# A change to a kernel

A Trainium2 kernel in Tile. Each change is traced through the code before it is run; then its result is given, and at the end why.

## The inputs

From the reference program:

~~~python
D_MODEL = 1024
BATCH = 1
SEQ = 256
DEPTH = 1
MEM_LEN = 256
POOL_WIDTH = D_MODEL // 2
POOL_WINDOWS = (2, 4, 8, 16)
POOL_GROUP = POOL_WIDTH // len(POOL_WINDOWS)
ATTN_WIDTH = D_MODEL - POOL_WIDTH
ATTN_HEAD_DIM = 64
ATTN_HEADS = ATTN_WIDTH // ATTN_HEAD_DIM
IN_WIDTH = POOL_WIDTH + 3 * ATTN_WIDTH
MOBA_BLOCK = 256
MOBA_TOPK = 3
Q_CHUNK = 16
XATTN_HEADS = 4
XATTN_HEAD_DIM = D_MODEL // XATTN_HEADS
D_FF = -(-8 * D_MODEL // (3 * 256)) * 256
DEEPNORM_ALPHA = (2.0 * DEPTH) ** 0.25
DEEPNORM_BETA = (8.0 * DEPTH) ** -0.25
LN_EPS = 1e-5
kernel_name = "hymba_pool_moba_deepnorm_layer"
_drawn_inputs = setup_inputs
def setup_inputs(seed: int = 0) -> dict:
    key = jax.random.key(seed)
    ks = jax.random.split(key, 20)
    f32 = jnp.float32
    nrm = lambda k, shape, s: jax.random.normal(k, shape, f32) * s
    L, D = DEPTH, D_MODEL
    return {
        "x": nrm(ks[0], (BATCH, SEQ, D), 1.0),
        "mem": nrm(ks[1], (BATCH, MEM_LEN, D), 1.0),
        "w_in": nrm(ks[2], (L, D, IN_WIDTH), D ** -0.5),
        "w_pool": nrm(ks[3], (L, len(POOL_WINDOWS), POOL_GROUP, POOL_GROUP), POOL_GROUP ** -0.5),
        "pool_scale": 1.0 + nrm(ks[4], (L, POOL_WIDTH), 0.02),
        "w_out": nrm(ks[5], (L, D, D), D ** -0.5 * DEEPNORM_BETA),
        "ln1_g": 1.0 + nrm(ks[6], (L, D), 0.02),
        "ln1_b": nrm(ks[7], (L, D), 0.02),
        "w_xq": nrm(ks[8], (L, D, D), D ** -0.5),
        "w_xkv": nrm(ks[9], (L, D, 2 * D), D ** -0.5),
        "w_xo": nrm(ks[10], (L, D, D), D ** -0.5 * DEEPNORM_BETA),
        "ln2_g": 1.0 + nrm(ks[11], (L, D), 0.02),
        "ln2_b": nrm(ks[12], (L, D), 0.02),
        "w_gate": nrm(ks[13], (L, D, D_FF), D ** -0.5),
        "w_up": nrm(ks[14], (L, D, D_FF), D ** -0.5),
        "w_down": nrm(ks[15], (L, D_FF, D), D_FF ** -0.5 * DEEPNORM_BETA),
        "ln3_g": 1.0 + nrm(ks[16], (L, D), 0.02),
        "ln3_b": nrm(ks[17], (L, D), 0.02),
    }
def setup_inputs(seed=0):
    import zlib
    import numpy as np
    out = dict(_drawn_inputs(seed))
    spreads = {}
    factors = {'pool_scale': 8.0,
     'ln1_b': 2.761,
     'ln2_g': 2.728,
     'ln2_b': 2.769,
     'ln3_g': 2.861,
     'ln3_b': 2.874}
    for name, (base, spread) in spreads.items():
        noise = np.random.default_rng([zlib.crc32(name.encode()), seed]).standard_normal(out[name].shape)
        drawn = base * np.exp(spread * noise) if base else spread * noise
        out[name] = __import__('jax').numpy.asarray(drawn.astype(out[name].dtype))
    for name, factor in factors.items():
        out[name] = (out[name] * factor).astype(out[name].dtype)
    return out
~~~

## The kernel

This version passes the check below. Parts that the changes do not touch are left out, as marked.

~~~python
from contextlib import ExitStack
import concourse.bass as bass
import concourse.tile as tile
from concourse import mybir
from concourse.masks import make_identity
from concourse._compat import with_exitstack
F32 = mybir.dt.float32
F32R = mybir.dt.float32r
AF = mybir.ActivationFunctionType
OP = mybir.AluOpType
AX = mybir.AxisListType
P = 128
D = 1024
S = 256
T = S // P
KD = D // P
CW = 256
HD = 64
XH = 4
DFF = 2816
FB = DFF // P
NFC = DFF // CW
WINDOWS = (2, 4, 8, 16)
PADW = 16
ALPHA = 2.0 ** 0.25
EPS = 1e-5
NEG = -3.0e38
RAW_BUFS, W_BUFS, LATE_BUFS = 7, 8, 1
A8_BUFS = 11
PR_BUFS = 6
BUSY = 7
MIXED = (2, 0)
CROSSED = (0,)
SINGLE = (2, 3, 6, 7)
DOWN = (1, 2, 3, 4, 5, 6, 7, 8, 10, 0, 9)
SUMMED = DOWN[:-2]
LAST = DOWN[-2:]
ALL = slice(None)
CUT = 640
def r32(t):
    return t.bitcast(F32)
class Stream:
    def __init__(self, nc, raw_pool, pool):
        self.nc, self.raw_pool, self.pool = nc, raw_pool, pool
        self.fourth, self.held_raw = {}, {}
        self.src, self.raws, self.tiles, self.homes = [], [], [], []
        self.loads, self.splits = {}, {}
        self.used, self.held = 0, True
        self.pace, self.asked = 1, 0
        self.cuts, self.casts = {}, {}
        self.homes_of, self.slots = {"ring": pool}, [[-1, "ring"] for _ in range(W_BUFS)]
        self.ahead, self.unsplit, self.apart = W_BUFS, [], False
    def add(self, src, parts=2):
        n = src.shape[1] // parts
        first = len(self.src)
        self.src += [src[:, i * n:(i + 1) * n, :] for i in range(parts)]
        return range(first, len(self.src))
    def add_fourth(self, src, of):
        number = len(self.src)
        self.src.append(src)
        self.fourth[number] = of
        self.held_raw[of] = number
        return number
    def before(self, number, load):
        self.loads.setdefault(number, []).append(load)
    def before_split(self, number, split):
        self.splits.setdefault(number, []).append(split)
    def fetch(self, upto, queue):
        while len(self.raws) < min(upto, len(self.src)):
# ... lines 70 to 75 left out
            else:
                raw = self.raw_pool.tile(self.shape(i), F32, tag="raw", name=f"w{i}r")
            if i in self.fourth:
                queue.dma_start(raw[:, 1:2, :], src)
            else:
                for s, q in self.cuts.get(i, [(slice(None), queue)]):
                    q.dma_start(raw[:, :, s], src[:, :, s])
            self.raws.append(raw)
    def shape(self, i):
        if i in self.fourth:
            i = self.fourth[i]
        return list(self.src[i].shape)
    def widen(self, kind, pool):
        self.homes_of[kind] = pool
        self.slots.append([-1, kind])
        self.ahead += 1
    def fetch_ahead(self):
        while len(self.raws) < len(self.src):
            i, done = len(self.raws), self.whole()
            waiting = [j for j in range(len(self.homes), i)
                       if self.held_raw.get(j, j) >= done]
            if len(waiting) >= RAW_BUFS:
                break
            self.fetch(i + 1, self.nc.sync)
    def narrow(self, kind):
        self.slots = [slot for slot in self.slots if slot[1] != kind]
        self.ahead -= 1
    def whole(self):
        return self.unsplit[0][0] if self.unsplit else len(self.tiles)
    def cast(self):
        nc, i = self.nc, len(self.tiles)
        for split in self.splits.pop(i, []):
            split()
        self.fetch(i + 1, nc.sync)
        raw = self.raws[i]
        slot = min(self.slots)
        slot[0], kind = i, slot[1]
        tags = [{"tag": "pair", "bufs": 3}] * 2 if kind == "spare" else [{"tag": "hi"}, {"tag": "lo"}]
        if kind == "last":
            _, n, width = shape = self.shape(i)
            both = self.homes_of[kind].tile([P, 2 * n, width], F32R, name=f"w{i}b", tag="a8")
            hi, lo = both[:, :n], both[:, n:]
        else:
            hi, lo = (self.homes_of[kind].tile(self.shape(i), F32R, name=f"w{i}{part}", **tag)
                      for part, tag in zip("hl", tags))
        for group in self.casts.get(i, [[slice(None)]]):
            for s in group:
                nc.scalar.copy(hi[:, :, s], raw[:, :, s])
            if i + 1 in self.fourth:
                self.fetch(i + 2, nc.sync)
                nxt = self.raws[i + 1]
                nc.vector.tensor_add(nxt[:, 0], self.raws[self.fourth[i + 1]][:, 0], nxt[:, 1])
            self.unsplit.append((i, hi, lo, slice(group[0].start, group[-1].stop)))
            if not self.apart:
                self.low()
        self.tiles.append((hi, lo))
        self.fetch_ahead()
    def low(self):
        if self.unsplit:
            i, hi, lo, s = self.unsplit.pop(0)
            self.nc.vector.tensor_sub(lo[:, :, s], self.raws[i][:, :, s], r32(hi[:, :, s]))
            self.fetch_ahead()
    def prepare(self, upto):
        while len(self.tiles) < min(upto, len(self.src)):
            self.cast()
        while self.whole() < min(upto, len(self.src)):
            self.low()
    def more(self, n=1):
        for _ in range(n):
            if len(self.tiles) < min(self.used + self.ahead, len(self.src)):
                self.cast()
    def next(self):
        if not self.held:
            self.prepare(min(self.used + self.ahead, len(self.tiles) + 1))
    def get(self, numbers, k):
        n = self.src[numbers[0]].shape[1]
        self.prepare(numbers[k // n] + 1)
        self.asked += 1
        if not self.held and self.asked % self.pace == 0:
            self.prepare(min(self.used + self.ahead, len(self.tiles) + 1))
        return self.parts_of(numbers, k)
    def parts_of(self, numbers, k):
        n = self.src[numbers[0]].shape[1]
        hi, lo = self.tiles[numbers[k // n]]
        return hi[:, k % n, :], lo[:, k % n, :]
    def rows(self, numbers):
        return sum(self.src[i].shape[1] for i in numbers)
    def done(self, numbers, k):
        n = self.src[numbers[0]].shape[1]
        if k % n == n - 1:
            self.used += 1
# ... lines 167 to 170 left out
):
    nc = tc.nc
    cp = ctx.enter_context(tc.tile_pool(name="const", bufs=1))
    dram = ctx.enter_context(tc.tile_pool(name="dram", bufs=1, space=bass.MemoryType.DRAM))
    rp = ctx.enter_context(tc.tile_pool(name="raw", bufs=RAW_BUFS, side="right"))
    wp = ctx.enter_context(tc.tile_pool(name="weights", bufs=W_BUFS))
    ap = ctx.enter_context(tc.tile_pool(name="acts", bufs=A8_BUFS))
    sp = ctx.enter_context(tc.tile_pool(name="small", bufs=3))
    pa = ctx.enter_context(tc.tile_pool(name="pacc", bufs=4, space=bass.MemoryType.PSUM))
    pb = ctx.enter_context(tc.tile_pool(name="pmisc", bufs=4, space=bass.MemoryType.PSUM))
    ctx.enter_context(tc.manual_schedule())
    early = ctx.enter_context(ExitStack())
    ep = early.enter_context(tc.tile_pool(name="early", bufs=1))
    def a8(name, dt=F32):
        return ap.tile([P, KD, S], dt, tag="a8", name=name)
    def bank(name):
        return pb.tile([P, 512], F32, tag="b", name=name)
    def accbank(name):
        return pa.tile([P, 512], F32, tag="acc", name=name)
    ws = Stream(nc, rp, wp)
    def cols(w, c):
        return ws.add(w[c])
    def rows(w, k0, c0, nk=1, width=D):
        return ws.add(w[k0 * P:(k0 + nk) * P, c0:c0 + width].rearrange("(k p) n -> p k n", p=P), 1)
    def block(w, at, shape):
        j, n = shape
        return w[at:at + P * j * n].rearrange("(p j n) -> p j n", p=P, j=j)
    c_qk = []
    for k in range(KD):
        if k < 3:
            first = [ws.add(block(w_qkv, (2 * k + j) * P * 512, (1, 512)), 1)[0] for j in range(2)]
            c_qk.append(range(first[0], first[1] + 1))
        else:
            c_qk.append(ws.add(block(w_qkv, k * P * 1024, (2, 512)), 1))
    c_v = [ws.add(block(w_qkv, (KD + i) * P * 1024, (2, 512)), 1) for i in range(KD // 2)]
    ws.cuts[0] = [(slice(0, 256), nc.scalar), (slice(256, 512), nc.scalar)]
    ws.casts[0] = [[slice(0, 128), slice(128, 256)], [slice(256, 512)]]
    c_u = [cols(w_u, c) for c in range(2)]
    c_xk = [cols(w_xk, c) for c in range(4)]
    mix_z = dram.tile([P, 2, len(MIXED), 512], F32, name="mix_z")
    mix_w = dram.tile([P, len(MIXED), 512], F32, name="mix_w")
# ... lines 212 to 216 left out
    for j in range(len(MIXED)):
        c_mix[j]["w"] = ws.add_fourth(mix_w[:, j:j + 1, :], c_mix[j]["y"])
    c_one = [rows(w_out, k, 0) for k in SINGLE]
    c_xv = [rows(w_xkv, k, D) for k in range(KD)]
    c_xq = [cols(w_xq, c) for c in range(4)]
    xo_z = dram.tile([P, 2, len(CROSSED), 512], F32, name="xo_z")
    xo_w = dram.tile([P, len(CROSSED), 512], F32, name="xo_w")
    c_xo = [{}]
    c_xo[0]["y"] = ws.add(w_xs[:, 0:2, 0, :], 1)[0]
    c_xo[0]["z"] = ws.add(xo_z[:, :, 0, :], 1)[0]
    c_xo[0]["o"] = ws.add(w_xs[:, 3, :, :], 1)[0]
    c_xo[0]["w"] = ws.add_fourth(xo_w[:, 0:1, :], c_xo[0]["y"])
    c_xone = [rows(w_xo, k, 0) for k in range(2 * len(CROSSED), KD)]
    c_gu = [ws.add(w_gu[c], 4) for c in range(NFC)]
    sum_z = dram.tile([P, 2, len(SUMMED), 512], F32, name="sum_z")
    sum_w = dram.tile([P, len(SUMMED), 512], F32, name="sum_w")
    c_dn = {}
    for j, c in enumerate(SUMMED):
        add = {"y": lambda: ws.add(w_sum[:, 0:2, j, :], 1)[0],
               "o": lambda: ws.add(w_sum[:, 3, j:min(j + 2, len(SUMMED)), :], 1)[0],
               "w": lambda: ws.add_fourth(sum_w[:, j:j + 1, :], c_dn[c]["y"]),
               "z": lambda: ws.add(sum_z[:, :, j, :], 1)[0]}
        c_dn[c] = {}
        for what in "ozyw" if c == SUMMED[-1] else "yowz" if j % 2 == 0 else "ywz":
            c_dn[c][what] = add[what]()
    for c in LAST:
        c_dn[c] = [ws.add(w_down[k * P:(k + 1) * P, :].rearrange("(k p) n -> p k n", p=P), 1)[0]
                   for k in (2 * c, 2 * c + 1)]
    xt = ap.tile([P, T, D], F32, tag="a8", name="xt")
    class Both:
        def __init__(self, name):
            self.tiles = [ap.tile([P, KD // 2, 2, S], F32R, tag="a8", name=f"{name}{i}") for i in range(2)]
        def parts(self, k, n, ts=ALL):
            t, j = self.tiles[k // 4], k % 4
            return t[:, j:j + n, 0, ts], t[:, j:j + n, 1, ts]
        def pair(self, k, ts=ALL):
            t, j = self.tiles[k // 4], k % 4
            return t[:, j, 0, ts], t[:, j, 1, ts]
        def both(self, k):
            return self.tiles[k // 4][:, k % 4].rearrange("p a s -> p (a s)")
    xT, mT = Both("xT"), Both("mT")
    def load_x():
        for t in range(T):
            nc.sync.dma_start(xt[:, t, :], x[t * P:(t + 1) * P, :])
    xr = a8("xr")
    home = [ap.tile([P, 4, 512], F32, tag="a8", name=f"wr{i}") for i in range(2)]
    ws.homes = [home[0][:, n:n + 1, :] for n in range(4)]
    ws.homes += [home[1][:, 0:1, :], home[1][:, 1:2, :], home[1][:, 2:4, :]]
    def load_xt(k, n=2):
        nc.sync.dma_start(xr[:, k:k + n, :], block(x_t, k * P * S, (n, S)))
    def split_xt(k, n=2):
        split(*xT.parts(k, n), xr[:, k:k + n, :])
    mr = []
    def load_mem():
        mr.append(a8("mr"))
        nc.sync.dma_start(mr[0], mem_t)
    def split_mem(k):
        split(*mT.parts(k, 4), mr[0][:, k:k + 4, :])
    pool_w = ep.tile([P, 4 * P + 4], F32, name="pool_w")
    psc = pool_w[:, 4 * P:]
    def load_pool():
        nc.sync.dma_start(pool_w, w_pool)
    gb, gbs = {}, {}
    def load_norm(tag, i, v):
        def load():
            if i not in gbs:
                gbs[i] = ap.tile([P, 2, D], F32, tag="a8", name=f"gb{i}")
            gb[tag, i] = gbs[i][:, "gb".index(tag), :]
            nc.sync.dma_start(gb[tag, i], v[None, :].to_broadcast([P, D]))
        return load
    ws.before(c_v[3][0], load_mem)
    for i in c_gu[1][:2]:
        ws.cuts[i] = [(slice(0, 256), nc.sync), (slice(256, 512), nc.sync)]
    ws.before(c_xk[1][0], load_pool)
    ws.before(c_mix[0]["y"], load_x)
    def begin_mix():
        nc.sync.dma_start(mix_z, w_mix[:, 1:3])
        nc.sync.dma_start(mix_w, w_mix[:, 1])
    def load_first():
        gbs[1] = ap.tile([P, 2, D], F32, tag="a8", name="gb1")
        nc.sync.dma_start(gbs[1], ln1[None, :, :].to_broadcast([P, 2, D]))
        gb["g", 1], gb["b", 1] = (gbs[1][:, i, :] for i in range(2))
    ws.before(c_xk[1][1], begin_mix)
    def begin_cross():
        nc.sync.dma_start(xo_z, w_xs[:, 1:3])
        nc.sync.dma_start(xo_w, w_xs[:, 1])
    turned = cp.tile([P, 2, KD], F32, name="turned")
# ... lines 304 to 310 left out
    THIRD = len(SUMMED) // 3
    def begin_sums(i):
        js = slice(i * THIRD, (i + 1) * THIRD)
        nc.sync.dma_start(sum_z[:, :, js], w_sum[:, 1:3, js])
    def begin_second(i):
        js = slice(i * THIRD, (i + 1) * THIRD)
        nc.sync.dma_start(sum_w[:, js], w_sum[:, 1, js])
    for i, c in enumerate((1, 2, 8)):
        ws.before(c_gu[c][0], lambda i=i: begin_sums(i))
        ws.before(c_gu[c][2], lambda i=i: begin_second(i))
    def add_to(dst, src):
        nc.gpsimd.dma_start(dst, src, accum_op=OP.add, max_dma_last_dim=8192)
    def add_quarters(i):
        js = slice(i * THIRD, (i + 1) * THIRD)
        add_to(sum_z[:, :, js], w_sum[:, 2:4, js])
        add_to(sum_w[:, js], sum_z[:, 1, js])
    ident = cp.tile([P, P], F32, name="ident")
    nc.vector.memset(ident, 0.0)
    make_identity(nc, ident, nomemset=True)
    ident_r = cp.tile([P, P], F32R, name="ident_r")
    nc.vector.tensor_copy(ident_r, ident)
    tri = ep.tile([P, S], F32, name="tri")
# ... lines 333 to 337 left out
    cnt = ep.tile([P, PADW], F32, name="cnt")
    nc.gpsimd.iota(cnt, pattern=[[1, PADW]], base=1, channel_multiplier=0,
                   allow_small_or_imprecise_dtypes=True)
    mhalf = cp.tile([P, 96], F32, name="mhalf")[:, 0:1]
    nc.vector.memset(mhalf, -0.5)
    upad = ep.tile([P, 4, PADW + S], F32, name="upad")
    nc.vector.memset(upad[:, :, :PADW], 0.0)
    fac = ep.tile([P, 4, PADW], F32, name="fac")
    def three(ps, w, y, start, stop, part=False):
        (wa, wb), (ya, yb) = w, y
        nc.tensor.matmul(ps, wa, ya, start=start, stop=False, skip_group_check=part)
        nc.tensor.matmul(ps, wa, yb, start=False, stop=False, skip_group_check=part)
        nc.tensor.matmul(ps, wb, ya, start=False, stop=stop, skip_group_check=part)
    def pair(hl, *ix):
        return hl[0][ix], hl[1][ix]
    def proj_both(pss, numbers, yT, group=KD):
        for k0 in range(0, KD, group):
# ... lines 355 to 360 left out
            for k in range(k0, k0 + group):
# ... lines 362 to 368 left out
                yield
    def proj_n(pss, numbers, yT, last=True):
        for k in range(KD):
            for t, ps in pss.items():
                three(ps, yT.pair(k, slice(t * P, (t + 1) * P)), ws.get(numbers, k), k == 0, k == KD - 1)
            if last:
                ws.done(numbers, k)
            yield
    def proj_rows(acc, chunks, get, pieces, first, last, free, again=False):
        last_k = sum(ws.rows(numbers) for numbers in chunks) - 1
        k0 = 0
        for numbers in chunks:
            nk = ws.rows(numbers)
            for t in sorted({piece[0] for piece in pieces}):
                for j in range(nk):
                    k = k0 + j
                    y = pair(get(k), ALL, slice(t * P, (t + 1) * P))
                    hi, lo = ws.get(numbers, j)
                    for piece in pieces:
                        if piece[0] == t:
                            s = slice(*piece[1:])
                            three(acc[piece], y, (hi[:, s], lo[:, s]), first and k == 0, last and k == last_k,
                                  again)
                    if free and t == pieces[-1][0]:
                        ws.done(numbers, j)
                    yield
            k0 += nk
    def run(gen, n=None):
        while n is None or n > 0:
            if next(gen, gen) is gen:
                return False
            n = None if n is None else n - 1
        return True
    def split(h, l, ps):
        nc.scalar.copy(h, ps)
        nc.vector.tensor_sub(l, ps, r32(h))
    def split_scaled(h, l, ps, scale):
        nc.scalar.mul(h, ps, scale)
        nc.vector.scalar_tensor_tensor(l, ps, scale, r32(h), op0=OP.mult, op1=OP.subtract)
    def transpose_tok(dst, tok, t, k0):
        ps = bank("tp")
        for k in range(4):
            nc.tensor.transpose(ps[:, k * P:(k + 1) * P], tok[:, (k0 + k) * P:(k0 + k + 1) * P], ident)
        ts = slice(t * P, (t + 1) * P)
        split(*dst.parts(k0, 4, ts), ps.rearrange("p (k t) -> p k t", k=4))
    def transpose_unit(dst, tok, t, k0):
        ps = bank("tp")
        for k in range(4):
            nc.tensor.transpose(ps[:, k * P:(k + 1) * P], tok[:, (k0 + k) * P:(k0 + k + 1) * P], ident)
        y = sp.tile([P, 4, P], F32, name="turn", tag="pr", bufs=PR_BUFS)
        for k in range(4):
            nc.scalar.activation(y[:, k, :], ps[:, k * P:(k + 1) * P], AF.Identity,
                                 bias=turned[:, 1, k0 + k:k0 + k + 1], scale=turned[:, 0, k0 + k:k0 + k + 1])
        hi, lo = dst.parts(k0, 4, slice(t * P, (t + 1) * P))
        nc.scalar.copy(hi, y)
        yield
        nc.vector.tensor_sub(lo, y, r32(hi))
    qkT = a8("qkT")
    qT, kT = qkT[:, 0:4, :], qkT[:, 4:8, :]
    def keep_busy(n):
        ps = bank("busy")
        spark = nc.const_aps.tensor(0.0, [P, P], F32)
        for _ in range(n):
            nc.tensor.matmul(ps[:, :P], spark, spark, start=True, stop=True)
    qk = [(accbank if i < 4 else bank)(f"pqk{i}") for i in range(8)]
    def keep_qk(i):
        dst, ps = qkT[:, i, :], qk[i]
        if i < 4:
            nc.scalar.mul(dst, ps[:, S:], HD ** -0.5)
            nc.vector.scalar_tensor_tensor(dst, ps[:, :S], HD ** -0.5, dst, op0=OP.mult, op1=OP.add)
        else:
            nc.scalar.copy(dst, ps[:, S:])
            nc.vector.tensor_add(dst, ps[:, :S], dst)
    def product_qk(k):
        x_hi, x_lo = xT.pair(k)
        first, last = k == 0, k == KD - 1
        def part(i):
            hl = ws.parts_of(c_qk[k], i // 4)
            return [w[:, i % 4 * P:(i % 4 + 1) * P] for w in hl]
        def high(i):
            nc.tensor.matmul(qk[i], part(i)[0], xT.both(k), start=first, stop=False, skip_group_check=True)
        def low(i):
            nc.tensor.matmul(qk[i][:, S:], part(i)[1], x_hi, start=False, stop=last, skip_group_check=True)
        def apart(two):
            for y, at in ((x_hi, slice(0, S)), (x_lo, slice(S, 2 * S))):
                for i in two:
                    nc.tensor.matmul(qk[i][:, at], part(i)[0], y, start=y is x_hi, stop=False, skip_group_check=True)
# ... lines 456 to 481 left out
        ws.before_split(c_qk[k][0], lambda k=k: split_xt(k))
# ... lines 483 to 499 left out
    ws.held = False
    for k in range(KD):
        ws.held = k >= 6
        product_qk(k)
    ws.held = False
    def exps(dst, src, mx, sign=1.0):
        sm = sp.tile([P, 2], F32, name="sm", bufs=6)
        for j in range(2):
            nc.scalar.activation(dst[:, j, :], src[:, j, :], AF.Exp, bias=mx[:, j:j + 1], scale=sign,
                                 accum_out=sm[:, j:j + 1])
        return sm
    def scaled(dst, sm):
        nc.vector.reciprocal(sm, sm)
        for j in range(2):
            nc.vector.tensor_scalar(dst[:, j, :], dst[:, j, :], sm[:, j:j + 1], None, op0=OP.mult)
    def negmax(src):
        mx = sp.tile([P, 2], F32, name="mx", bufs=6)
        nc.vector.tensor_reduce(mx, src, op=OP.max, axis=AX.X, negate=True)
        return mx
    probs = {}
    def scores(hq, t):
# ... lines 521 to 529 left out
        for j in range(2):
            pr = sp.tile([P, 2, S], F32, name="pr", bufs=PR_BUFS)[:, :, :w]
            mx = sp.tile([P, 2], F32, name="mx", bufs=6)
# ... lines 533 to 537 left out
        for pr, sm in todo:
            scaled(pr, sm)
    cT = ap.tile([P, 2, 4, S], F32R, tag="a8", name="cT")
    forms = ap.tile([P, len(MIXED), 8, P], F32, tag="a8", name="forms")
    pts, mixed = {}, {}
    def home_of(k):
        if k in SINGLE:
            return cT[:, 0, SINGLE.index(k), :], cT[:, 1, SINGLE.index(k), :]
        i, f = MIXED.index(k // 2), 2 * (k % 2)
        return forms[:, i, f:f + 2, :].rearrange("p t s -> p (t s)"), None
    def add_forms(q, eng=nc.vector):
        eng.tensor_sub(q[..., 4:6, :], q[..., 0:2, :], q[..., 1:4:2, :])
        eng.tensor_sub(q[..., 6, :], q[..., 5, :], q[..., 0, :])
        eng.tensor_add(q[..., 7, :], q[..., 2, :], q[..., 6, :])
    def mix_forms(i):
        t = ap.tile([P, 2, 8, P], F32R, tag="a8", name=f"mix{i}")
        mixed[i] = t[:, 0], t[:, 1]
        split(*mixed[i], forms[:, i])
    def probs_t(hp):
# ... lines 557 to 563 left out
        sb = sp.tile([P, 2, 512], F32, name="sb", tag="pair", bufs=3)
# ... lines 565 to 568 left out
    vt = sp.tile([P, T, 512], F32, name="vt", tag="pair", bufs=3)
    def attend(hp):
        s0, s1 = pts[hp]
        po = bank("po")
# ... lines 573 to 577 left out
        hi, lo = home_of(4 + hp)
# ... lines 579 to 583 left out
    def windows(c):
        cur, n = upad[:, 2 * c:2 * c + 2, :], 1
        for j, g in enumerate((2 * c, 2 * c + 1)):
            while n < WINDOWS[g]:
                nxt = ep.tile([P, 2, PADW + S], F32, name="win", bufs=4)
                nc.gpsimd.tensor_add(nxt[:, j:, 2 * n - 1:], cur[:, j:, 2 * n - 1:], cur[:, j:, n - 1:PADW + S - n])
                cur, n = nxt, 2 * n
            sums[g] = cur[:, j, :]
            nc.gpsimd.tensor_mul(sums[g][:, PADW:2 * PADW], sums[g][:, PADW:2 * PADW], fac[:, g, :])
    def pool_diff(g):
        pl = upad[:, g, PADW:]
        nc.vector.scalar_tensor_tensor(pl, sums[g][:, PADW:], 1.0 / WINDOWS[g], pl, op0=OP.mult, op1=OP.subtract)
    def mix_pool(g):
        pm = bank("pm")
        nc.tensor.matmul(pm[:, :S], pool_w[:, g * P:(g + 1) * P], upad[:, g, PADW:], start=True, stop=True)
        hi, lo = home_of(g)
        nc.scalar.activation(hi, pm[:, :S], AF.Copy, bias=0.0, scale=psc[:, g:g + 1])
        if lo is not None:
            nc.vector.scalar_tensor_tensor(lo, pm[:, :S], psc[:, g:g + 1], r32(hi),
                                           op0=OP.mult, op1=OP.subtract)
    def do_v():
        pieces = [(t, 0, 512) for t in range(T)]
        acc = {piece: accbank("pv") for piece in pieces}
        yield from proj_rows(acc, c_v, xT.pair, pieces, True, True, True)
        for piece in pieces:
            nc.scalar.copy(vt[:, piece[0], :], acc[piece])
    def do_u():
        for c in range(2):
            pss = [accbank("pu") for _ in range(2)]
            yield from proj_both(pss, c_u[c], xT)
            for f, ps in enumerate(pss):
                y = upad[:, 2 * c + f, PADW:]
                nc.scalar.copy(y, ps[:, S:])
                nc.vector.tensor_add(y, ps[:, :S], y)
            windows(c)
            if c == 0:
                add_to(mix_w, mix_z[:, 1])
    xkT = (a8("xkTh", F32R), a8("xkTl", F32R))
    def split_both(hi, lo, left, pss):
        for f, ps in enumerate(pss):
            nc.scalar.copy(hi[:, f], ps[:, :S])
        for f, ps in enumerate(pss):
            nc.vector.tensor_sub(left[:, f], ps[:, :S], r32(hi[:, f]))
        for f, ps in enumerate(pss):
            nc.vector.tensor_add(lo[:, f], ps[:, S:], left[:, f])
    def do_xk():
        for c in range(4):
            pss = [accbank("pxk") for _ in range(2)]
            yield from proj_both(pss, c_xk[c], mT, KD if c else 4)
            left = sp.tile([P, 2, S], F32, name="xkl", tag="pr", bufs=PR_BUFS)
            split_both(*[y[:, 2 * c:2 * c + 2, :] for y in xkT], left, pss)
    v, u, xk = do_v(), do_u(), do_xk()
    ws.pace = 3
# ... lines 637 to 657 left out
    ws.held = True
# ... lines 659 to 661 left out
    ws.held = False
# ... lines 663 to 669 left out
    ws.pace = 2
# ... lines 671 to 679 left out
    ws.pace = 1
    early.close()
    late = ctx.enter_context(tc.tile_pool(name="late", bufs=LATE_BUFS))
    rows_of = {}
    class Norm:
        def __init__(self, i, t, tok, dst=None):
            self.i, self.tok = i, tok
            if i not in rows_of:
                rows_of[i] = ap.tile([P, T, D], F32, tag="a8", name=f"r{i}")
            self.r = rows_of[i][:, t, :]
            self.dst = self.r if dst is None else dst
            self.st = sp.tile([P, 4, 6], F32, name="st")
            self.n = 0
        def add(self, c0, c1, acc):
            self.sum(c0, c1, acc)
            self.measure(c0, c1)
        def sum(self, c0, c1, acc):
            s = slice(c0, c1)
            nc.vector.scalar_tensor_tensor(self.r[:, s], self.tok[:, s], ALPHA, acc, op0=OP.mult, op1=OP.add)
        def measure(self, c0, c1, src=None):
            nc.vector.bn_stats(self.st[:, self.n, :], self.r[:, c0:c1] if src is None else src)
            if self.n == 0:
                squares = self.st[:, 0, 2:3]
                nc.vector.tensor_scalar(squares, squares, EPS * D, None, op0=OP.add)
            self.n += 1
        def stats(self):
            self.mv = sp.tile([P, 2], F32, name="mv")
            nc.vector.bn_aggr(self.mv, self.st[:, :self.n, :])
            self.rs = sp.tile([P, 1], F32, name="rs")
            nc.gpsimd.tensor_tensor(self.rs, self.mv[:, 1:2], mhalf, op=OP.pow)
        def centre(self, c0, c1, src=None):
            s = slice(c0, c1)
            r = self.r[:, s]
            nc.vector.scalar_tensor_tensor(r, r if src is None else src, self.mv[:, 0:1], gb["g", self.i][:, s],
                                           op0=OP.subtract, op1=OP.mult)
        def scale(self, c0, c1):
            s = slice(c0, c1)
            nc.vector.scalar_tensor_tensor(self.dst[:, s], self.r[:, s], self.rs, gb["b", self.i][:, s],
                                           op0=OP.mult, op1=OP.add)
        def scale_rows(self, c0, c1):
            s = slice(c0, c1)
            nc.scalar.activation(self.dst[:, s], self.r[:, s], AF.Copy, bias=0.0, scale=self.rs)
        def add_bias(self, c0, c1):
            s = slice(c0, c1)
            nc.gpsimd.tensor_add(self.dst[:, s], self.dst[:, s], gb["b", self.i][:, s])
        def unit(self):
            for c0, c1 in HALVES:
                s = slice(c0, c1)
                nc.vector.tensor_scalar(self.r[:, s], self.r[:, s], self.mv[:, 0:1], self.rs,
                                        op0=OP.subtract, op1=OP.mult)
        def vectors(self):
            for c0, c1 in HALVES:
                s = slice(c0, c1)
                nc.vector.tensor_mul(self.r[:, s], self.r[:, s], gb["g", self.i][:, s])
                yield
                nc.vector.tensor_add(self.r[:, s], self.r[:, s], gb["b", self.i][:, s])
                yield
        def finish(self):
            self.stats()
            for half in HALVES:
                self.centre(*half)
            for half in HALVES:
                self.scale(*half)
    HALVES = ((0, 512), (512, D))
    PIECES = tuple((t, *half) for t in range(T) for half in HALVES)
    def until(gen):
        for got in gen:
            if got is not None:
                return got
    h1 = ap.tile([P, T, D], F32, tag="a8", name="h1")
    PLAN = {"y": ((0, 2, 2), (1, 3, 7)), "z": ((1, 5, 5), (0, 7, 4)), "w": ((0, 4, 3), (1, 6, 6))}
    mm = {n: accbank(f"m{n}") for n in (2, 3, 1, 6)}
    mm |= {n: bank(f"m{n}") for n in (5, 7, 4, 0)}
    def seven(m, numbers, forms, ahead=True):
        for what, j in (("y", 0), ("z", 0), ("y", 1), ("z", 1), ("o", 0), ("w", 0), ("w", 1)):
            for half, of, n, form in ([(0, 0, 1, 0), (1, 1, 1, 0)] if what == "o" else
# ... lines 756 to 766 left out
    class Shared:
        def __init__(self, norms, m):
            self.norms, self.m = norms, m
            self.sums = [sp.tile([P, 512], F32, name=name, tag="pr", bufs=PR_BUFS) for name in ("m1", "u2", "u3")]
        def residual(self, t, half, y):
            norm, s = self.norms[t], slice(*half)
            nc.vector.scalar_tensor_tensor(norm.r[:, s], norm.tok[:, s], ALPHA, y, op0=OP.mult, op1=OP.add)
        def combine(self, *rows):
            for _ in self.parts(*rows):
                pass
        def parts(self, *rows):
            m, (m1, u2, u3) = self.m, self.sums
            lower, upper = HALVES
            if 0 in rows:
                nc.scalar.copy(m1, m[1])
                self.residual(0, lower, m[1])
                nc.vector.tensor_add(u2, m[6], m1)
                self.residual(0, upper, m[5])
            if 1 in rows:
                nc.vector.tensor_add(u3, m[7], u2)
            yield
            if 1 in rows:
                self.residual(1, upper, m[5])
            for t in rows:
                r = self.norms[t].r[:, slice(*upper)]
                nc.vector.tensor_sub(r, r, (u2, u3)[t])
            if 1 in rows:
                self.residual(1, lower, u3)
    def add(norm, c0, c1, acc):
        nc.vector.tensor_add(norm.r[:, c0:c1], acc, norm.r[:, c0:c1])
    def ones(m, numbers, get, ahead=True):
        if ahead:
            ws.prepare(ws.used + ws.ahead)
        ws.held = True
        for piece, n in zip(PIECES, (2, 3, 4, 0)):
            yield from proj_rows({piece: m[n]}, numbers, get, [piece], n == 0, True, piece == PIECES[-1], True)
            yield piece, m[n]
# ... lines 804 to 808 left out
    for t, norm in enumerate(norms):
        shared.combine(t)
        for half in HALVES:
            add(norm, *half, until(mix)[1])
            norm.measure(*half)
        if t == 0:
# ... lines 815 to 817 left out
            for half in HALVES:
                norm.scale_rows(*half)
            add_to(xo_z, w_xs[:, 2:4])
            norm.add_bias(0, D)
            add_to(xo_w, xo_z[:, 1])
    run(mix)
    ws.held = False
    for _ in range(2):
        ws.next()
    norm.finish()
    h1T = Both("h1T")
    xv = [ap.tile([P, T, D], F32R, tag="a8", name=f"xv{i}") for i in range(2)]
    def do_xv():
        acc = {piece: accbank("xv") for piece in PIECES}
        yield from proj_rows(acc, c_xv, mT.pair,
                             PIECES, True, True, True)
        for t, c0, c1 in PIECES:
            split(xv[0][:, t, c0:c1], xv[1][:, t, c0:c1], acc[t, c0, c1])
    gv = do_xv()
    run(gv, 8)
    for t in range(T):
        for k0 in (0, 4):
            transpose_tok(h1T, h1[:, t, :], t, k0)
            run(gv, 2)
    run(gv)
    crossed, formed = {}, {}
    others = [ap.tile([P, 2, 4, S], F32R, tag="a8", name="others")]
    xqT, xpr, xpt = {}, {}, {}
    def do_xq(h):
        pss = [(bank if h == 0 else accbank)("pxq") for _ in range(2)]
        yield from proj_both(pss, c_xq[h], h1T)
        xqT[h] = hi, lo = [sp.tile([P, 2, S], F32R, name=f"xq{i}", tag="pr", bufs=PR_BUFS) for i in range(2)]
        left = sp.tile([P, 2, S], F32, name="xql", tag="pr", bufs=PR_BUFS)
        for f, ps in enumerate(pss):
            nc.scalar.mul(hi[:, f], ps[:, :S], 256 ** -0.5)
            nc.vector.scalar_tensor_tensor(left[:, f], ps[:, :S], 256 ** -0.5, r32(hi[:, f]),
                                           op0=OP.mult, op1=OP.subtract)
            nc.vector.scalar_tensor_tensor(lo[:, f], ps[:, S:], 256 ** -0.5, left[:, f],
                                           op0=OP.mult, op1=OP.add)
    def xscores(h, home=None):
        ps = (home or bank("xs")).rearrange("p (t s) -> p t s", t=2)
        q_hi, q_lo = xqT[h]
        order = [(t, kk, q_hi, k) for t in range(T) for kk in range(2) for k in xkT]
        order += [(t, kk, q_lo, xkT[0]) for t in range(T) for kk in range(2)]
        for n, (t, kk, q, k) in enumerate(order):
            nc.tensor.matmul(ps[:, t, :], q[:, kk, t * P:(t + 1) * P], k[:, 2 * h + kk], start=n == 0,
                             stop=q is q_lo and kk == 1, skip_group_check=True)
        pr = sp.tile([P, 2, S], F32, name="xpr", tag="pr", bufs=PR_BUFS)
        xpr[h] = pr, exps(pr, ps, negmax(ps))
    def xscaled(h):
        pr, sm = xpr[h]
        scaled(pr, sm)
        xpr[h] = pr
    def xprobs_t(h, home=None):
        pp = (home or bank("xpt")).rearrange("p (s t) -> p s t", s=2)
        for s in range(2):
            for t in range(T):
                nc.tensor.transpose(pp[:, s, t * P:(t + 1) * P], xpr[h][:, t, s * P:(s + 1) * P], ident)
        st = sp.tile([P, 2, 2, S], F32R, name="xst", tag="pair", bufs=3)
        xpt[h] = st[:, 0], st[:, 1]
        split(*xpt[h], pp)
    def xattend(h, home=None):
        po = (home or bank("xo")).rearrange("p (d t) -> p d t", d=2)
        for dd in range(2):
            for s in range(2):
                c = h * 256 + dd * P
                three(po[:, dd, :], pair(xv, ALL, s, slice(c, c + P)), pair(xpt[h], ALL, s), s == 0, s == 1)
        if h in CROSSED:
            q = sp.tile([P, 8, P], F32, name="xforms", tag="pair", bufs=3)
            nc.scalar.copy(q[:, 0:4].rearrange("p (d t) s -> p d (t s)", d=2), po)
            add_forms(q)
            t = ap.tile([P, 2, 8, P], F32R, tag="a8", name=f"cross{h}")
            crossed[h] = t[:, 0], t[:, 1]
            formed[h] = q
            return
        if h == 3:
            others.append(sp.tile([P, 2, 2, S], F32R, name="other", tag="pair", bufs=3))
        t, j = others[-1], 2 * (h - 1) % 4
        split(t[:, 0, j:j + 2, :], t[:, 1, j:j + 2, :], po)
    ws.widen("late", late)
    ws.widen("last", late)
    xq = [do_xq(h) for h in range(XH)]
    run(xq[0], 6)
    ws.held = True
    run(xq[0])
    ws.apart = True
    def more(n=1):
        for _ in range(n):
            ws.more()
            ws.low()
    more()
    run(xq[1], 7)
    ws.more()
    xscores(0)
    ws.low()
    xscaled(0)
    run(xq[1])
    run(xq[2], 3)
    xprobs_t(0)
    more()
    run(xq[2], 4)
    ws.more()
    xscores(1)
    ws.low()
    xscaled(1)
    run(xq[2])
    xattend(0)
    run(xq[3], 3)
    xprobs_t(1)
    split(*crossed[0], formed[0])
    more()
    run(xq[3], 4)
    ws.more()
    xscores(2)
    ws.low()
    xscaled(2)
    more()
    run(xq[3], 5)
    xattend(1)
    run(xq[3])
    homes = [bank(f"x{i}") for i in range(4)]
    xm = {n: accbank(f"x{n}") for n in (2, 3, 5, 7)} | {1: homes[3], 4: homes[2], 6: homes[0], 0: homes[1]}
    def shared_product(what, at):
        number = c_xo[0][what]
        ws.prepare(number + 1)
        hi, lo = ws.tiles[number]
        for half, n, form in at:
            three(xm[n], pair(crossed[0], ALL, form), (hi[:, half], lo[:, half]), True, True, True)
        ws.used += 1
    def other(k):
        return others[k == 4 or k == 5][:, 0, k % 4], others[k == 4 or k == 5][:, 1, k % 4]
    def first_rows(k, *pieces):
        return proj_rows({p: xm[2 + PIECES.index(p)] for p in pieces}, [c_xone[k]], lambda _: other(k), pieces,
                         False, True, False, True)
    h2T = Both("h2T")
    h2 = ap.tile([P, T, D], F32, tag="a8", name="r2")
    rows_of[2] = h2
    norms = [Norm(2, t, h1[:, t, :]) for t in range(T)]
    shared = Shared(norms, xm)
    shared_product("y", PLAN["y"])
    xprobs_t(2, homes[0])
    more()
    shared_product("z", PLAN["z"])
    more()
    run(first_rows(0, *PIECES[:2]))
    ws.more()
    xscores(3, homes[1])
    ws.low()
    ws.more()
    xscaled(3)
    ws.low()
    run(first_rows(1, *PIECES[:2]))
    xattend(2, homes[2])
    shared_product("o", [(0, 1, 0)])
    shared_product("w", PLAN["w"][1:])
    ws.used -= 1
    ws.more()
    xprobs_t(3, homes[1])
    ws.low()
    run(first_rows(2, *PIECES[:2]))
    shared_product("w", PLAN["w"][:1])
    first = shared.parts(0)
    next(first)
    xattend(3, homes[1])
    run(first)
    run(first_rows(3, *PIECES[:2]))
    more()
    warm = sp.tile([P, 40], F32, name="warm", bufs=1)[:, 0:1]
    nc.scalar.activation(warm, mhalf, AF.Silu, bias=0.0, scale=1.0)
    norm, second = norms[0], shared.parts(1)
    for piece in PIECES[:2]:
        for k in (4, 5):
            run(first_rows(k, piece))
        add(norm, *piece[1:], xm[2 + PIECES.index(piece)])
        norm.measure(*piece[1:])
    norm.stats()
    next(second)
    norm.unit()
    def last_rows():
        for piece, n in zip(PIECES[2:], (4, 0)):
            yield from proj_rows({piece: xm[n]}, c_xone, other, [piece], n == 0, True, piece == PIECES[-1], True)
            yield piece, xm[n]
    xo = last_rows()
    norm = norms[1]
    run(second)
    add(norm, *HALVES[0], until(xo)[1])
    norm.measure(*HALVES[0])
# ... lines 1005 to 1007 left out
    upper = transpose_unit(h2T, h2[:, 0, :], 0, 4)
    next(upper)
    add(norm, *HALVES[1], until(xo)[1])
    run(upper)
    norm.measure(*HALVES[1])
    norm.stats()
    for half in HALVES:
        norm.centre(*half)
        norm.scale(*half)
    run(xo)
    ws.apart = False
    gT, shared = {}, []
    def gated_parts(c):
        if c in SUMMED:
            t = (late if c == 8 else ap).tile([P, 2, 8, P], F32R, tag="a8", name=f"g{c}")
            gT[c] = t[:, 0], t[:, 1]
            return
        if not shared:
            shared.append(ap.tile([P, 2, 8, P], F32R, tag="a8", name="go"))
        j = LAST.index(c)
        gT[c] = tuple(shared[0][:, n, 4 * j:4 * j + 4] for n in range(2))
    def gated_pair(c, k, t):
        return pair(gT[c], ALL, 2 * k + t)
    sg0 = sp.tile([P, T, CW], F32, name="sg", tag="pr", bufs=PR_BUFS)
    def gated_row(t, ps):
        sg = sg0[:, t, :]
        nc.scalar.activation(sg, ps[:, :CW], AF.Silu, bias=0.0, scale=1.0)
        nc.vector.tensor_mul(sg, sg, ps[:, CW:])
    def gated_t():
        pt = bank("pgt").rearrange("p (f t) -> p f t", f=2)
        for t in range(T):
            for f in range(2):
                nc.tensor.transpose(pt[:, f, t * P:(t + 1) * P], sg0[:, t, f * P:(f + 1) * P], ident)
        gated_parts(0)
        split(gT[0][0], gT[0][1], pt.rearrange("p f (t s) -> p (f t) s", t=T))
    class Gated:
        def __init__(self, c, pss):
            self.c, self.pss = c, pss
            self.forms = sp.tile([P, 8, P], F32, name="sq", tag="pair", bufs=3)
            gate = self.forms[:, 0:4].rearrange("p (f t) s -> p f (t s)", f=2)
            self.sums = [gate, sp.tile([P, 2, S], F32, name="sg", tag="pr", bufs=PR_BUFS)]
        def add(self):
            for i, y in enumerate(self.sums):
                for f in range(2):
                    ps = self.pss[2 * i + f]
                    nc.scalar.copy(y[:, f, :], ps[:, S:])
                    nc.vector.tensor_add(y[:, f, :], ps[:, :S], y[:, f, :])
        def multiply(self):
            gate, up = self.sums
            nc.scalar.activation(gate, gate, AF.Silu, bias=0.0, scale=1.0)
            nc.vector.tensor_mul(gate, gate, up)
        def split(self):
            gated_parts(self.c)
            hi, lo = gT[self.c]
            q, n = self.forms, 4
            if self.c in SUMMED:
                n = 8
                add_forms(q)
            split(hi[:, :n], lo[:, :n], q[:, :n])
    first = [bank("pg") for t in range(T)]
    gu0 = proj_n({0: first[0]}, c_gu[0], h2T, False)
    run(gu0, 7)
    transpose_tok(h2T, h2[:, 1, :], 1, 0)
    run(gu0)
    ws.narrow("last")
    ws.ahead -= 1
    gated_row(0, first[0])
    transpose_tok(h2T, h2[:, 1, :], 1, 4)
    ws.held = False
    run(proj_n({1: first[1]}, c_gu[0], h2T))
    gated_row(1, first[1])
    left, later = None, norms[0].vectors()
    for c in range(1, NFC):
        pss = [(accbank if c % 2 else bank)("pg") for _ in range(4)]
        if c == 3:
            ws.ahead += 1
            ws.widen("spare", sp)
            for i in range(2):
                add_quarters(i)
# ... lines 1087 to 1093 left out
        if left:
            left.split()
            run(later, 2)
        else:
# ... lines 1098 to 1105 left out
        ws.held = False
    ws.next()
    def store(t, y, c0, c1, queue=nc.sync):
        queue.dma_start(out[t * P:(t + 1) * P, c0:c1], y[:, c0:c1])
    m = {n: accbank(f"m{n}") for n in (1, 2, 3, 5)}
    m |= {n: bank(f"m{n}") for n in (7, 6, 4, 0)}
    begun = set()
    def into(n, y, w, cols=ALL, ps=None):
        three((m[n] if ps is None else ps)[:, cols], y, w, n not in begun, True, True)
        begun.add(n)
# ... lines 1116 to 1122 left out
        for what in order:
# ... lines 1124 to 1131 left out
    QUARTERS = {2: (0, 0, 512), 3: (0, 512, D), 4: (1, 0, 512), 0: (1, 512, D)}
# ... lines 1133 to 1151 left out
    def down():
        for c in SUMMED:
            yield from summed(c)
# ... lines 1155 to 1162 left out
    rest = [sp.tile([P, CW], F32R, name=f"rest{i}", tag="pr", bufs=PR_BUFS) for i in range(2)]
# ... lines 1164 to 1166 left out
    for half in HALVES:
# ... lines 1168 to 1171 left out
    for half in HALVES:
        norm.centre(*half)
    for half in HALVES:
# ... lines 1175 to 1188 left out
    diag = sp.tile([P, P], F32, name="diag", tag="pr", bufs=PR_BUFS)
    nc.scalar.activation(diag, ident, AF.Copy, bias=0.0, scale=norm.rs)
# ... lines 1191 to 1200 left out
_INS = ["x", "x_t", "mem_t", "w_qkv", "w_u", "w_pool", "w_out", "w_mix", "ln1", "w_xq", "w_xk",
        "w_xkv", "w_xo", "w_xs", "ln2_g", "ln2_b", "ln2_t", "w_gu", "w_down", "w_sum", "ln3_g", "ln3_b"]
def kernel(**inputs):
# ... lines 1204 to 1209 left out
    def transposed(a):
        return a.reshape(S, KD, P).transpose(2, 1, 0)
    def chunks(w):
        return w.reshape(KD, P, -1, CW).transpose(2, 1, 0, 3)
    given["w_pool"] = np.concatenate([given["w_pool"].transpose(1, 0, 2).reshape(P, 4 * P),
                                      given["pool_scale"].reshape(4, P).T], axis=1)
    def blocks(a, groups):
        a = a.reshape(-1, P, a.shape[1])
        return np.concatenate([a[g].transpose(1, 0, 2).ravel() for g in groups])
# ... lines 1219 to 1228 left out
    def quarters(w, which):
        w = w.reshape(-1, 2, P, 2, 512)[list(which)]
        return np.stack([w[:, i, :, j].transpose(1, 0, 2) for i, j in ((1, 0), (1, 1), (0, 1), (0, 0))], axis=1)
    given["w_sum"], given["w_mix"] = quarters(given["w_down"], SUMMED), quarters(given["w_out"], MIXED)
    given["w_xs"] = quarters(given["w_xo"], CROSSED)
    for name in _INS:
        a = np.ascontiguousarray(given[name])
        arrays[f"in_{name}"] = a
        args.append(nc.dram_tensor(f"in_{name}", a.shape, mybir.dt.from_np(a.dtype), kind="ExternalInput").ap())
    args.append(nc.dram_tensor("out_0", (S, D), F32, kind="ExternalOutput").ap())
# ... lines 1239 to 1243 left out
~~~

## The check

Each version is built for the chip and then run in the instruction-level simulator with its race detector on. The run must end, and the outputs must be finite and agree with the reference within bounds. A version can fail by a data race, a semaphore race, a deadlock, NaN or inf, wrong values, a read of memory that it has not written, or a refusal by the build. The simulator fills memory that was never written with NaN and refuses most reads of bytes that still belong to an earlier tile. Tile gives a tile its slot at its first write; tiles of one tag take their slots in the order in which the code first writes them, while other ready work may be reordered; a deadlock over slots is found when the kernel is built.

## Change 1, to the kernel above

~~~diff
--- before.py
+++ after.py
@@ -30,7 +30,7 @@
 PR_BUFS = 6
 BUSY = 7
 MIXED = (2, 0)
-CROSSED = (0,)
+CROSSED = (0, 1)
 SINGLE = (2, 3, 6, 7)
 DOWN = (1, 2, 3, 4, 5, 6, 7, 8, 10, 0, 9)
 SUMMED = DOWN[:-2]
@@ -111,7 +111,7 @@
         slot = min(self.slots)
         slot[0], kind = i, slot[1]
         tags = [{"tag": "pair", "bufs": 3}] * 2 if kind == "spare" else [{"tag": "hi"}, {"tag": "lo"}]
-        if kind == "last":
+        if kind in ("last", "acts"):
             _, n, width = shape = self.shape(i)
             both = self.homes_of[kind].tile([P, 2 * n, width], F32R, name=f"w{i}b", tag="a8")
             hi, lo = both[:, :n], both[:, n:]
@@ -221,11 +221,15 @@
     c_xq = [cols(w_xq, c) for c in range(4)]
     xo_z = dram.tile([P, 2, len(CROSSED), 512], F32, name="xo_z")
     xo_w = dram.tile([P, len(CROSSED), 512], F32, name="xo_w")
-    c_xo = [{}]
+    c_xo = [{}, {}]
     c_xo[0]["y"] = ws.add(w_xs[:, 0:2, 0, :], 1)[0]
-    c_xo[0]["z"] = ws.add(xo_z[:, :, 0, :], 1)[0]
     c_xo[0]["o"] = ws.add(w_xs[:, 3, :, :], 1)[0]
-    c_xo[0]["w"] = ws.add_fourth(xo_w[:, 0:1, :], c_xo[0]["y"])
+    c_xo[1]["y"] = ws.add(w_xs[:, 0:2, 1, :], 1)[0]
+    for j in range(2):
+        c_xo[j]["z"] = ws.add(xo_z[:, :, j, :], 1)[0]
+    for j in range(2):
+        c_xo[j]["w"] = ws.add_fourth(xo_w[:, j:j + 1, :], c_xo[j]["y"])
+    c_xo[1]["o"] = c_xo[0]["o"]
     c_xone = [rows(w_xo, k, 0) for k in range(2 * len(CROSSED), KD)]
     c_gu = [ws.add(w_gu[c], 4) for c in range(NFC)]
     sum_z = dram.tile([P, 2, len(SUMMED), 512], F32, name="sum_z")
@@ -841,7 +845,7 @@
             run(gv, 2)
     run(gv)
     crossed, formed = {}, {}
-    others = [ap.tile([P, 2, 4, S], F32R, tag="a8", name="others")]
+    others = ap.tile([P, 2, 4, S], F32R, tag="a8", name="others")
     xqT, xpr, xpt = {}, {}, {}
     def do_xq(h):
         pss = [(bank if h == 0 else accbank)("pxq") for _ in range(2)]
@@ -866,7 +870,9 @@
         xpr[h] = pr, exps(pr, ps, negmax(ps))
     def xscaled(h):
         pr, sm = xpr[h]
-        scaled(pr, sm)
+        nc.vector.reciprocal(sm, sm)
+        for t in range(T):
+            nc.scalar.activation(pr[:, t, :], pr[:, t, :], AF.Copy, bias=0.0, scale=sm[:, t:t + 1])
         xpr[h] = pr
     def xprobs_t(h, home=None):
         pp = (home or bank("xpt")).rearrange("p (s t) -> p s t", s=2)
@@ -890,10 +896,8 @@
             crossed[h] = t[:, 0], t[:, 1]
             formed[h] = q
             return
-        if h == 3:
-            others.append(sp.tile([P, 2, 2, S], F32R, name="other", tag="pair", bufs=3))
-        t, j = others[-1], 2 * (h - 1) % 4
-        split(t[:, 0, j:j + 2, :], t[:, 1, j:j + 2, :], po)
+        j = 2 * (h - len(CROSSED))
+        split(others[:, 0, j:j + 2, :], others[:, 1, j:j + 2, :], po)
     ws.widen("late", late)
     ws.widen("last", late)
     xq = [do_xq(h) for h in range(XH)]
@@ -910,42 +914,42 @@
     ws.more()
     xscores(0)
     ws.low()
+    run(xq[1])
     xscaled(0)
-    run(xq[1])
-    run(xq[2], 3)
+    run(xq[2], 4)
     xprobs_t(0)
     more()
-    run(xq[2], 4)
+    run(xq[2], 3)
     ws.more()
     xscores(1)
     ws.low()
+    run(xq[2])
     xscaled(1)
-    run(xq[2])
+    run(xq[3], 1)
     xattend(0)
     run(xq[3], 3)
     xprobs_t(1)
     split(*crossed[0], formed[0])
     more()
-    run(xq[3], 4)
+    run(xq[3], 3)
     ws.more()
     xscores(2)
     ws.low()
-    xscaled(2)
-    more()
     run(xq[3], 5)
     xattend(1)
     run(xq[3])
+    xscaled(2)
+    more()
     homes = [bank(f"x{i}") for i in range(4)]
     xm = {n: accbank(f"x{n}") for n in (2, 3, 5, 7)} | {1: homes[3], 4: homes[2], 6: homes[0], 0: homes[1]}
-    def shared_product(what, at):
-        number = c_xo[0][what]
+    def products(j, what, at):
+        number = c_xo[j][what]
         ws.prepare(number + 1)
         hi, lo = ws.tiles[number]
         for half, n, form in at:
-            three(xm[n], pair(crossed[0], ALL, form), (hi[:, half], lo[:, half]), True, True, True)
-        ws.used += 1
+            three(xm[n], pair(crossed[j], ALL, form), (hi[:, half], lo[:, half]), j == 0, True, True)
     def other(k):
-        return others[k == 4 or k == 5][:, 0, k % 4], others[k == 4 or k == 5][:, 1, k % 4]
+        return others[:, 0, k], others[:, 1, k]
     def first_rows(k, *pieces):
         return proj_rows({p: xm[2 + PIECES.index(p)] for p in pieces}, [c_xone[k]], lambda _: other(k), pieces,
                          False, True, False, True)
@@ -954,46 +958,52 @@
     rows_of[2] = h2
     norms = [Norm(2, t, h1[:, t, :]) for t in range(T)]
     shared = Shared(norms, xm)
-    shared_product("y", PLAN["y"])
+    ws.widen("acts", ap)
+    ws.widen("acts", ap)
+    products(0, "y", PLAN["y"])
+    ws.used += 1
+    products(0, "o", [(0, 1, 0)])
     xprobs_t(2, homes[0])
     more()
-    shared_product("z", PLAN["z"])
+    products(0, "z", PLAN["z"][:1])
+    split(*crossed[1], formed[1])
+    xscores(3, homes[1])
+    xscaled(3)
     more()
-    run(first_rows(0, *PIECES[:2]))
-    ws.more()
-    xscores(3, homes[1])
-    ws.low()
-    ws.more()
-    xscaled(3)
-    ws.low()
-    run(first_rows(1, *PIECES[:2]))
+    products(1, "y", PLAN["y"])
+    products(1, "o", [(1, 1, 0)])
+    ws.used += 2
+    products(1, "z", PLAN["z"][:1])
     xattend(2, homes[2])
-    shared_product("o", [(0, 1, 0)])
-    shared_product("w", PLAN["w"][1:])
-    ws.used -= 1
-    ws.more()
     xprobs_t(3, homes[1])
-    ws.low()
-    run(first_rows(2, *PIECES[:2]))
-    shared_product("w", PLAN["w"][:1])
+    for j in range(2):
+        products(j, "w", PLAN["w"][1:])
     first = shared.parts(0)
     next(first)
     xattend(3, homes[1])
     run(first)
-    run(first_rows(3, *PIECES[:2]))
+    more()
+    for k in range(2):
+        run(first_rows(k, *PIECES[:2]))
     more()
     warm = sp.tile([P, 40], F32, name="warm", bufs=1)[:, 0:1]
     nc.scalar.activation(warm, mhalf, AF.Silu, bias=0.0, scale=1.0)
     norm, second = norms[0], shared.parts(1)
     for piece in PIECES[:2]:
-        for k in (4, 5):
+        for k in (2, 3):
             run(first_rows(k, piece))
         add(norm, *piece[1:], xm[2 + PIECES.index(piece)])
         norm.measure(*piece[1:])
+    for j in range(2):
+        products(j, "z", PLAN["z"][1:])
+    ws.used += 2
     norm.stats()
     next(second)
     norm.unit()
     def last_rows():
+        for j in range(2):
+            products(j, "w", PLAN["w"][:1])
+        ws.used += 2
         for piece, n in zip(PIECES[2:], (4, 0)):
             yield from proj_rows({piece: xm[n]}, c_xone, other, [piece], n == 0, True, piece == PIECES[-1], True)
             yield piece, xm[n]
@@ -1070,6 +1080,8 @@
     transpose_tok(h2T, h2[:, 1, :], 1, 0)
     run(gu0)
     ws.narrow("last")
+    ws.narrow("acts")
+    ws.ahead -= 1
     ws.ahead -= 1
     gated_row(0, first[0])
     transpose_tok(h2T, h2[:, 1, :], 1, 4)
~~~

### Trace

**Step 1. The hunks in order.**
- `CROSSED = (0, 1)`: `xo_z` becomes [P,2,2,512], `xo_w` [P,2,512], `w_xs` [P,4,2,512]; `c_xone` shrinks to rows 4..7.
- `cast`: kind `"acts"` takes one tile with tag `a8`, as `"last"` does, but from `ap`.
- Stream order becomes y0, o, y1, z0, z1, w0, w1, then four `c_xone` chunks.
- `others`: one a8 tile, and the extra "pair" tile goes.
- `xscaled`: the multiply moves to `nc.scalar.activation`.
- `xattend`: `j = 2 * (h - len(CROSSED))`.
- The calls among the `xq` runs move; `products(j, ...)` replaces `shared_product`; two `widen("acts", ap)`.
- Products and rows are reordered over banks `xm`, with new `ws.used` sums.
- `narrow("acts")` and one more `ws.ahead -= 1`.

**Step 2. Weight layout.** Does `quarters` give what the chunks slice? `w_xo` reshapes to (4,2,128,2,512), the selection keeps 2, and the stack gives [P,4,2,512]. Chunk `w_xs[:, 3, :, :]` is [P,2,512], with j on axis 1. `products(0, "o", [(0, 1, 0)])` takes half 0 and `products(1, "o", [(1, 1, 0)])` half 1, so each j gets its own quarter. Chunk z_j is `xo_z[:, :, j, :]`, [P,2,512]. `c_xone` has indices 0..3 for rows 4..7; heads 2 and 3 write `others` at j = 0 and 2, and `other(k)` reads k = 0..3. The indices agree.

**Step 3. The fourth chunks.** Who forms w0 and w1? `if i + 1 in self.fourth` fires at the cast of z1, adding y0's raw row 0 to `nxt[:, 1]`, and at the cast of w0, adding y1's. `held_raw` keeps y0 counted as waiting until w0 is split, and y1 until w1 is. At the cast of z1 the necessary raws are y0, y1, z1 and w0, within 7. A fetch beyond them stops at `if len(waiting) >= RAW_BUFS`. No needed raw is overwritten.

Could z or w be fetched from DRAM before `add_to(xo_z, ...)` is written in the code? That add stands in the `c_one` phase. Counting from the first `c_one` chunk, casts reach at most about 4 + 8 and raws 7 further, 19; y0 is number 4 + 8 + 8 = 20, and z0 is 23. The loads follow the adds. `begin_cross`'s hook lies in lines left out and is unchanged.

**Step 4. Weight slots.** Total `used` increments: y0 1; o and y1 2; z0 and z1 2; w0 and w1 2. That is 7 for 7 chunks. Each comes after the chunk's last read: the o chunk is counted after `products(1, "o", ...)`, z after `PLAN["z"][1:]`, w after `PLAN["w"][:1]`. With B for y0, the largest forced number before z is counted is xone3 = B+10, so 11 tiles with `used` = B+3: 8 in use of 12 slots (8 ring, late, last, two acts). `min(self.slots)` takes the -1 entries first, then the oldest.

After `gu0`: `ahead` goes 12, 11, 10, 9, 8, while `narrow("acts")` removes both acts slots at once, leaving 9. Among the last 12 chunks three are removed, so the oldest remaining is at most i-9, and `i < used + 8` makes that one finished. At c == 3 both become 10, where the gaps only make the oldest older. A slot is never taken from an unread chunk.

**Step 5. a8 slots, 11 of 8 KiB.** An acts tile is [P,4,512] or [P,2,1024] of four bytes: 8 KiB, so the slot size stays. Are there enough? After `run(xq[3])` h1T is free. Live: xkT 2, xv 2, h1, cross0, a norm tile if loaded: 7. The first acts tile makes 8, cross1 at `split(*crossed[1], formed[1])` 9. `xscores(3, ...)` is the last read of xkT: 7, and the second acts tile makes 8. `others` at `xattend(2)` 9, h2 at `next(first)` 10. `xattend(3)` then frees xv. h2T comes after the crossed tiles' last read in `last_rows`. The acts chunks are consumed in `last_rows`, well before g1..g7 fill the pool. Before the gated loop the peak is 10, so one slot remains there with the norm tile counted.

**Step 6. "pr" and "pair" rings.** pr first writes: hi0, left0, lo0, pr0, hi1, left1, lo1, pr1, hi2, left2, lo2, pr2, hi3, left3, lo3, pr3, m1, u2. Tile 7 can take hi0's place, read by `xscores(0)` earlier. By tile 10 (left2) pr0 is freed by `xprobs_t(0)`; by tile 14 pr1 is freed by `xprobs_t(1)`; by tile 15 hi2 is read by `xscores(2)`. Every release stands earlier in the code.
pair: st0, q0, st1, q1, st2, st3 on three slots. q1 follows st0, read by `xattend(0)`; st2 follows q0, read by `split(*crossed[0], formed[0])`; st3 follows st1, read by `xattend(1)`. No slot cycle appears.

**Step 7. PSUM banks.** The scratch banks are also accumulators. homes[3] is m1, started by j=0's o and added to by j=1's. homes[0] holds `xprobs_t(2)` and becomes m6 only in the later w[1:] products. homes[1] serves `xscores(3)`, `xprobs_t(3)`, `xattend(3)`, then m0, begun with `first` true by `n == 0`. homes[2] serves `xattend(2)`, then m4 in `last_rows`. Tile orders each reuse after the instructions that read it.

Could a start clear a partial sum? The Trainium skill's PSUM page says a `first_mm` matmul clears the bits of the whole bank on the quadrants it writes. `j == 0` starts each n once, and nothing else starts in that bank before j = 1 and the rows add. The first start covers all 512 columns and 128 partitions, so the later adds find set bits.

**Step 8. Completeness before reads.** `next(first)` reads m1, m6 and m5: o for both j, w[1:] for both j, z[:1] for both j all precede it. m7, from z[1:] for both j, precedes `next(second)`, which forms u3. m2 and m3 receive y for both j and then rows 0..3 before `add`. m4 gets w[:1] for both j, then the rows with `first` false. The sums match those of one head, added over two.

**Step 9. The ACT scaling.** `AF.Copy` with `scale=sm[:, t:t + 1]` multiplies by a [128,1] operand, as the ScalarE page allows; `pr` is SBUF fp32 and written in place element by element. `sm` is written by `exps` and then by the reciprocal. Each `xscaled(h)` precedes `xprobs_t(h)`: number 2's now follows `run(xq[3])` but still precedes `xprobs_t(2, homes[0])`. `run(xq[3])` runs the generator's last four steps.

**Step 10. Weighing.** No fault was found. The riskiest new access is the acts weight tile in the a8 pool; the count of 10 against `A8_BUFS = 11`, with xkT released by `xscores(3, homes[1])` before `others` and h2 are written, closes it. Next is the early w[1:] use with z still uncounted, closed by the 12 slots. Remaining doubt lies in omitted loads and in the accuracy of a second head's combined products. The forecast is that the version passes.

Verdict before the run: it passes the check (chance of passing: 83 in 100).

### Result

The version passed the check.

## Why change 1 passed

A near version read memory that it had not written, or went out of bounds:

~~~text
RuntimeError: Attempt to read data for psum tensor x7_1813 (id: 86) accessed memory that's potentially conflicting with
  - pxq_1699 (line 189, id: 75)
~~~

From that version to this one:

~~~diff
--- before.py
+++ after.py
@@ -915,15 +915,16 @@
     xscores(0)
     ws.low()
+    run(xq[1])
     xscaled(0)
-    run(xq[1])
-    run(xq[2], 3)
+    run(xq[2], 4)
     xprobs_t(0)
     more()
-    run(xq[2], 4)
+    run(xq[2], 3)
     ws.more()
     xscores(1)
     ws.low()
+    run(xq[2])
     xscaled(1)
-    run(xq[2])
+    run(xq[3], 1)
     xattend(0)
     run(xq[3], 3)
@@ -931,13 +932,13 @@
     split(*crossed[0], formed[0])
     more()
-    run(xq[3], 4)
+    run(xq[3], 3)
     ws.more()
     xscores(2)
     ws.low()
-    xscaled(2)
-    more()
     run(xq[3], 5)
     xattend(1)
     run(xq[3])
+    xscaled(2)
+    more()
     homes = [bank(f"x{i}") for i in range(4)]
     xm = {n: accbank(f"x{n}") for n in (2, 3, 5, 7)} | {1: homes[3], 4: homes[2], 6: homes[0], 0: homes[1]}
@@ -994,11 +995,14 @@
         add(norm, *piece[1:], xm[2 + PIECES.index(piece)])
         norm.measure(*piece[1:])
+    for j in range(2):
+        products(j, "z", PLAN["z"][1:])
+    ws.used += 2
     norm.stats()
+    next(second)
     norm.unit()
     def last_rows():
         for j in range(2):
-            for what, at in (("z", PLAN["z"][1:]), ("w", PLAN["w"][:1])):
-                products(j, what, at)
-        ws.used += 4
+            products(j, "w", PLAN["w"][:1])
+        ws.used += 2
         for piece, n in zip(PIECES[2:], (4, 0)):
             yield from proj_rows({piece: xm[n]}, c_xone, other, [piece], n == 0, True, piece == PIECES[-1], True)
~~~

The place most easily broken is `nc.vector.tensor_add(u3, m[7], u2)` in `Shared.parts`, reached at the first step of `shared.parts(1)`. The deciding rule comes from the code: a generator's body runs only when it is advanced, so the products into bank 7 must be issued before `second` is.

Bank 7 is written by `PLAN["z"][1:]`, that is `(0, 7, 4)`. Here both heads' products for it are issued by `products(j, "z", PLAN["z"][1:])`, directly after the first two pieces, and `next(second)` follows. The first one, with `j == 0`, starts the bank; the second adds to it.

In the near version those products stood inside `last_rows`, which does nothing until `until(xo)`. It had no `next(second)` before `norm.unit()`, so `second` was first advanced by `run(second)`, which precedes `until(xo)`. The `tensor_add` therefore read bank 7 before any product had been written there. The message names exactly that: a read of `x7_1813` whose bytes still belonged to `pxq_1699`, an accumulator bank of `do_xq`. Bank 4, from `PLAN["w"][:1]`, may stay in `last_rows`, since only the pieces yielded there are read from it.

On a chip. No chip run of this version is shown, and a pass in the simulator leaves that open.

The trace in hindsight. The forecast was right. Step 8 decided it: "m7, from z[1:] for both j, precedes `next(second)`, which forms u3" is the very order that the near version lacked. Step 10 ranked the a8 pool first and did not name this read.

Recounted: y0 is number 4 + 8 + 8 = 20 and z0 is 23; `used` rises by 1 + 2 + 2 + 2 = 7; `ahead` falls from 12 to 8 over nine remaining slots.

Step 3 left `begin_cross`'s hook to lines left out, and step 5 allowed for an omitted a8 load. Step 10 left open the omitted loads and the second head's accuracy; the result settles both for this check.

To carry over. When products into a PSUM bank move into or out of a generator, find where the products are issued (inside a generator, only when it is advanced to them), and check that this comes before every read of their result, including reads inside another generator.
